# A change to a kernel

A Trainium2 kernel in Tile. Each change is traced through the code before it is run; then its result is given, and at the end why.

## The inputs

From the reference program:

~~~python
D_MODEL = 1024
BATCH = 1
SEQ = 1024
DEPTH = 1
DEC_BATCH = 8
DEC_SEQ = 4
PAST_LEN = 512
PAGE_SIZE = 128
MIX_WIDTH = D_MODEL
ATTN_WIDTH = MIX_WIDTH // 2
SSM_WIDTH = MIX_WIDTH - ATTN_WIDTH
HEAD_DIM = 64
N_HEADS = ATTN_WIDTH // HEAD_DIM
SSM_GROUP = 16
N_GROUPS = SSM_WIDTH // SSM_GROUP
STATE_DIM = 64
D_FF = 4 * D_MODEL
PLE_DIM = 256
Q_BLOCK = 128
IN_WIDTH = 3 * ATTN_WIDTH + N_HEADS + SSM_WIDTH
ALPHA = (2.0 * DEPTH) ** 0.25
BETA = (8.0 * DEPTH) ** -0.25
LN_EPS = 1e-5
FGATE_BIAS = 3.0
DT_MIN = 1e-3
DT_MAX = 1e-1
NEG_INF = -1e30
kernel_name = "fox_s5_parallel_heads_deepnorm_step"
~~~

The reference program's inputs, by name, type and shape:

~~~text
x_prompt: float32 [1, 1024, 1024]
x_sample: float32 [8, 4, 1024]
cache_k: float32 [1, 40, 128, 8, 64]
cache_v: float32 [1, 40, 128, 8, 64]
cache_logf: float32 [1, 40, 128, 8]
state_re: float32 [1, 8, 32, 64]
state_im: float32 [1, 8, 32, 64]
page_table: int32 [8, 4]
p_prompt: float32 [1, 1, 1024, 256]
p_sample: float32 [1, 8, 4, 256]
ln_in_g: float32 [1024]
ln_in_b: float32 [1024]
w_in: float32 [1, 1024, 2056]
b_f: float32 [1, 8]
lam_re: float32 [1, 32, 64]
lam_im: float32 [1, 32, 64]
log_dt: float32 [1, 32]
b_re: float32 [1, 32, 64, 16]
b_im: float32 [1, 32, 64, 16]
c_re: float32 [1, 32, 16, 64]
c_im: float32 [1, 32, 16, 64]
d_skip: float32 [1, 32, 16]
w_glu: float32 [1, 512, 512]
b_glu: float32 [1, 512]
w_out: float32 [1, 1024, 1024]
ln1_g: float32 [1, 1024]
ln1_b: float32 [1, 1024]
w_up: float32 [1, 1024, 4096]
w_down: float32 [1, 4096, 1024]
w_pe: float32 [1, 256, 1024]
w_pg: float32 [1, 1024, 1024]
b_pg: float32 [1, 1024]
ln2_g: float32 [1, 1024]
ln2_b: float32 [1, 1024]
~~~

## The kernel

This version passes the check below. Parts that the changes do not touch are left out, as marked.

~~~python
from contextlib import ExitStack
import numpy as np
import concourse.bass as bass
import concourse.tile as tile
from concourse import mybir
F32 = mybir.dt.float32
F32R = mybir.dt.float32r
I32 = mybir.dt.int32
U32 = mybir.dt.uint32
AF = mybir.ActivationFunctionType
ALU = mybir.AluOpType
AX = mybir.AxisListType
PSUM = bass.MemoryType.PSUM
DRAM = bass.MemoryType.DRAM
D = 1024
T = 1024
NS = 32
NT = T + NS
KD = D // 128
CH = NT // 3
HN = NT // 2
PC = NT // 4
H = 8
HD = 64
AW = 512
# ... lines 26 to 28 left out
NG = 32
GH = 16
FF = 4096
# ... lines 32 to 60 left out
def fox_s5_step(tc, a, o):
    nc = tc.nc
    V, S, G, PE, SY = nc.vector, nc.scalar, nc.gpsimd, nc.tensor, nc.sync
    ctx = ExitStack()
    def pool(name, bufs=1, stack=ctx, side="left", space=None):
# ... lines 66 to 69 left out
    def tt(e, out, x, y, op):
        e.tensor_tensor(out, x, y, op=op)
    def ts(e, out, x, s1, op0, s2=None, op1=None):
# ... lines 73 to 76 left out
    def stt(out, x, s, y, op0, op1):
        V.scalar_tensor_tensor(out=out, in0=x, scalar=s, in1=y, op0=op0, op1=op1)
    def f(x):
        return x.bitcast(F32)
    MUL, ADD, SUB, MAX, MIN = ALU.mult, ALU.add, ALU.subtract, ALU.max, ALU.min
    cp = pool("const")
    dp = pool("dram", space=DRAM)
    wp = pool("wts")
    cur = {}
    def psum(name, **bufs):
        if cur:
            cur["ctx"].close()
        cur["ctx"] = ExitStack()
        cur["pool"] = pool(name, stack=cur["ctx"], space=PSUM)
        cur["bufs"] = bufs
    def bank2(name, tag="w"):
        return cur["pool"].tile([128, 2, 512], F32, tag=tag, name=name, bufs=cur["bufs"][tag])
    def bank(name="x", tag="b"):
        return cur["pool"].tile([128, 512], F32, tag=tag, name=name, bufs=cur["bufs"][tag])
# ... lines 96 to 112 left out
    tiles = [(i * 128, 128) for i in range(8)] + [(T, NS)]
# ... lines 114 to 120 left out
        SY.dma_start(out=t, in_=vec.rearrange("(k p) -> p k", p=128))
# ... lines 122 to 124 left out
        SY.dma_start(out=t, in_=vec.rearrange("(o d) -> o d", o=1).broadcast_to([128, D]))
        return t
    def split(x, hi, lo, e=V):
        S.copy(hi, x)
        tt(e, lo, x, f(hi), SUB)
# ... lines 130 to 133 left out
    def load_w(ap, nk=8):
        raw = wp.tile([128, nk, 128], F32, tag="raw", name="raw", bufs=2)
        SY.dma_start(out=raw, in_=ap.rearrange("(k p) c -> p k c", p=128))
        hi = wp.tile([128, nk, 128], F32R, tag="whi", name="whi", bufs=2)
        lo = wp.tile([128, nk, 128], F32R, tag="wlo", name="wlo", bufs=2)
# ... lines 139 to 149 left out
    def dense(w, x, nk, n=CH, last=CH):
        p2, p1 = bank2("mm2"), bank("mm1")
        mm3([(p2[:, 0, :n], 0, n), (p2[:, 1, :n], n, n), (p1[:, :last], 2 * n, last)], w, x, nk)
        return p2[:, :, :n], p1[:, :last]
    def ln_norm(p, halves, r):
        st = p.tile([128, 2, 6], F32, tag="lnst", name="st", bufs=3)
# ... lines 156 to 158 left out
        V.bn_aggr(out=mv[:r], in_=st[:r])
# ... lines 160 to 169 left out
    with ExitStack() as st0:
        lp = pool("ln0", stack=st0, side="right")
        def load_x(i):
            t0, r = tiles[i]
            xt = lp.tile([128, D], F32, tag="x", name="xt", bufs=4)
# ... lines 175 to 177 left out
        def prep(i):
            xt = xts[i] if i < len(xts) else load_x(i)
# ... lines 180 to 185 left out
        SY.dma_start(out=ident, in_=a["consts"][:, IDENT:IDENT + 128])
        gr = lp.tile([16, 128], F32, name="gr")
# ... lines 188 to 192 left out
        for k in range(0, KD, 2):
            raw = wp.tile([128, 2, AW], F32, tag="raw", name="rawv", bufs=2)
# ... lines 195 to 199 left out
        ps = bank("psg", "f")
# ... lines 201 to 203 left out
        for i, (t0, r) in enumerate(tiles):
# ... lines 205 to 216 left out
            for k in range(0, KD, 4):
                x, hi, lo = (z[:, k:k + 4, :r] if z is hf else z[:, k:k + 4, t0:t0 + r] for z in (hf, hhi, hlo))
# ... lines 219 to 226 left out
            if thin:
                xx = lp.tile([128, KD, 2 * NS], F32R, name="xx")
# ... lines 229 to 249 left out
    SY.dma_start(out=cst[:, TRI:OM], in_=a["consts"][:, TRI:OM])
# ... lines 251 to 259 left out
    with ExitStack() as st1:
# ... lines 261 to 275 left out
        ps = flip()
# ... lines 277 to 281 left out
        SY.dma_start(out=ldt, in_=a["log_dt"].broadcast_to([128, NG]))
# ... lines 283 to 316 left out
        th, mg = small("th"), small("mg")
# ... lines 318 to 322 left out
        S.activation(out=sn, in_=thr, func=AF.Sin)
        S.activation(out=cs, in_=thr, func=AF.Abs)
        S.activation(out=cs, in_=cs, func=AF.Sin, scale=-1.0, bias=hpi)
# ... lines 326 to 370 left out
        p1, p2 = (sc.tile([128, 9, NG], F32, name=n) for n in ("p1", "p2"))
# ... lines 372 to 418 left out
        fr, fh, fl_ = (sc.tile([128, 16], F32, name=n) for n in ("fr", "fh_", "fl_"))
# ... lines 420 to 453 left out
        def operators(m):
# ... lines 455 to 490 left out
            for u in range(2):
                stt(ks[:, u, 0:16], cst[:, I16:I16 + 16], dsk[:, 2 * m + u:2 * m + u + 1], ks[:, u, 0:16], MUL, ADD)
# ... lines 493 to 501 left out
        def chunks(w):
            for c in range(3):
                ps = bank("mmc", ptag[0])[:, :CH]
                mm3([(ps, c * CH, CH)], w, (hhi, hlo), KD)
                yield c, ps
        u_t = {}
        def project_u(m):
# ... lines 509 to 512 left out
            for c, ps in chunks(w):
                n = min(CH, T - c * CH)
                x = ps[:, 0:n].rearrange("p (c l) -> p c l", l=L)
                S.copy(us[:, :, c * step:c * step + n // L].rearrange("p l c -> p c l"), x)
            S.copy(us[:, 4:8, NC:CB].rearrange("p t b -> p b t"),
# ... lines 518 to 524 left out
        def mixer(m):
            ut, q_, pt_, tp = u_t.pop(m), qt.pop(m), pts.pop(m), toep.pop(m)
            q4 = slice(4 * m, 4 * m + 4)
            xs = sp.tile([128, 4, 2, CB], F32, tag="xs", name="xs")
            for q in range(4):
# ... lines 530 to 536 left out
                S.copy(xs[:, q].rearrange("p r c -> p (r c)"), ps[:, 0:2 * CB])
# ... lines 538 to 546 left out
            tt(V, xb, xb, rb, SUB)
# ... lines 548 to 554 left out
            ga, gb = xa, xb
# ... lines 556 to 560 left out
            tt(V, hb, gb, si, MUL)
            tt(V, ra, ga, si, MUL)
            tt(V, rb, gb, co, MUL)
            for g2 in range(2):
                e = slice(g2 * 64, g2 * 64 + 64)
                tt(V, hs[0:64, :, g2, 1:], ha[e], hb[e], SUB)
# ... lines 567 to 592 left out
        SY.dma_start(out=idx, in_=pt32)
        pf = ep.tile([32, 128, H], F32, tag="e", name="pf")
        G.indirect_dma_start(out=pf.rearrange("n t h -> n (t h)"), out_offset=None,
                             in_=a["cache_logf"][0].rearrange("n t h -> n (t h)"),
                             in_offset=bass.IndirectOffsetOnAxis(ap=idx.bitcast(U32), axis=0))
# ... lines 598 to 602 left out
        SY.dma_start(out=c2[:, 0], in_=pfd.rearrange("b h t -> (b h) t"))
        G.memset(c2[:, 1], 1.0)
        pc = ep.tile([64, 512], F32, tag="e", name="pc")
        V.tensor_tensor_scan(out=pc, data0=c2[:, 1], data1=c2[:, 0], initial=0.0, op0=MUL, op1=ADD)
        SY.dma_start(out=pcd, in_=pc)
# ... lines 608 to 612 left out
        SY.dma_start(out=rawf, in_=w_in[:, 3 * AW:3 * AW + H].rearrange("(k p) c -> p k c", p=128))
# ... lines 614 to 616 left out
        tt(V, wf[:, :, 32:40], rawf, f(wf[:, :, 0:8]), SUB)
        bf = sc.tile([8, 1], F32, name="bf")
        SY.dma_start(out=bf, in_=a["b_f"].rearrange("o h -> h o"))
        fx = ep.tile([8, 3, CH], F32, tag="e", name="fx")
        for c in range(3):
            ps = bank("mmf", "b")[0:40, :CH]
            for k in range(KD):
                for i, x in enumerate((hhi, hlo)):
                    PE.matmul(ps, lhsT=wf[:, k], rhs=x[:, k, c * CH:(c + 1) * CH],
                              start=(k == 0 and i == 0), stop=(k == KD - 1 and i == 1))
            S.copy(fx[:, c], ps[32:40])
            stt(fx[:, c], ps[0:8], bf, fx[:, c], ADD, ADD)
        fxf = fx.rearrange("p c n -> p (c n)")
        ps = flip()
        for i, (t0, r) in enumerate(tiles):
# ... lines 632 to 635 left out
        S.copy(A[:, 0:64], ps[:, 0:64])
        S.copy(A[0:NS, 64:72], ps[0:NS, 64:72])
        S.activation(out=B, in_=A, func=AF.Abs)
        S.activation(out=B, in_=B, func=AF.Exp, scale=-1.0)
        ts(V, C, B, 1.0, ADD)
        S.activation(out=Dd, in_=C, func=AF.Ln)
        stt(B, C, 1.0, B, SUB, SUB)
        V.reciprocal(C, C)
        tt(V, B, B, C, MUL)
        tt(V, Dd, Dd, B, SUB)
        stt(A, A, 0.0, Dd, MIN, SUB)
        SY.dma_start(out=a["o_fp"].rearrange("(i p) h -> p i h", p=128),
                     in_=A[:, 0:64].rearrange("p (i h) -> p i h", h=8))
        SY.dma_start(out=a["o_fs"], in_=A[0:NS, 64:72])
        lf = ep.tile([8, NT], F32, tag="e", name="lf")
        for u in range(3):
# ... lines 652 to 659 left out
            S.copy(lf[:, u * 512:u * 512 + w_], ps[0:8, 0:w_])
        SY.dma_start(out=lfd.rearrange("b h t -> h b t"), in_=lf[:, T:NT].rearrange("p (b t) -> p b t", t=4))
# ... lines 662 to 664 left out
        V.tensor_tensor_scan(out=c_, data0=one, data1=lf[:, 0:T], initial=0.0, op0=MUL, op1=ADD)
        cx = ep.tile([128, T], F32R, tag="e", name="cx")
        S.copy(cx[0:8], c_)
        tt(V, cx[32:40], c_, f(cx[0:8]), SUB)
# ... lines 669 to 675 left out
        def project_k(m):
            w = load_w(w_in[:, AW + 128 * m:AW + 128 * (m + 1)])
            ke = ep.tile([128, NT], F32, tag="e", name="ke")
            for c, ps in chunks(w):
# ... lines 680 to 682 left out
                S.copy(ke[:, cs_], ps)
                V.tensor_copy(kh, ke[:, cs_])
                tt(V, kl, ke[:, cs_], f(kh), SUB)
                SY.dma_start(out=kkd[0, 128 * m:128 * m + 128, cs_], in_=f(kh))
                SY.dma_start(out=kkd[1, 128 * m:128 * m + 128, cs_], in_=f(kl))
            G.tensor_copy(ks_t[:, m], ke[:, T:NT])
            cs_ = slice(128 * m, 128 * m + 128)
            for u in range(3):
# ... lines 691 to 697 left out
                if u < 2:
                    S.copy(kt.rearrange("p i c -> p (i c)"), p2_)
                    SY.dma_start(out=a["o_kp"].rearrange("(i p) c -> p i c", p=128)[:, 4 * u:4 * u + 4, cs_], in_=kt)
                else:
                    kt = ep.tile([NS, 128], F32, tag="kts", name="kts", bufs=1)
                    S.copy(kt, p2_[0:NS, 0:128])
                    SY.dma_start(out=a["o_ks"][:, cs_], in_=kt)
        def project_q(m):
            w = load_w(w_in[:, 128 * m:128 * (m + 1)])
            for c, ps in chunks(w):
# ... lines 708 to 711 left out
                stt(ql, ps, -0.125, f(qh), MUL, SUB)
# ... lines 713 to 715 left out
        def last_states():
# ... lines 717 to 721 left out
            S.copy(so[:, 0:2].rearrange("p u c -> p (u c)"), ps[:, 0:256])
            S.copy(so[0:NG, 2], ps[0:NG, 256:384])
            for ri, nm in enumerate(("re", "im")):
                cs_ = slice(ri * 64, ri * 64 + 64)
                G.dma_start(out=a["o_s%ss" % nm].rearrange("(u b) g p -> (b g) u p", u=2), in_=so[:, 0:2, cs_])
# ... lines 727 to 738 left out
    psum("psB", s=3, t=2, o=1, f=2)
    ptag[0] = "f"
    qctx, actx, h1bctx, h1ctx, smctx, gctx = (ExitStack() for _ in range(6))
# ... lines 742 to 744 left out
    def slot(j, d=F32R):
# ... lines 746 to 759 left out
        SY.dma_start(out=f(qb[0:64]), in_=qd[1, hs_, 0:T])
        SY.dma_start(out=f(kb[0:64]), in_=kkd[0, hs_, 0:T])
        SY.dma_start(out=f(qb[64:68]), in_=cad[h, 0:4])
        SY.dma_start(out=f(kb[64:68]), in_=cad[h, 4:8])
# ... lines 764 to 766 left out
        SY.dma_start(out=vs_[h], in_=vd[0:T].rearrange("(i p) c -> p i c", p=128)[:, :, h * 64:h * 64 + 64])
    def weights(h):
        qa, qb, ka, kb = ins_.pop(h)
        nm = ap_.tile([128, 8], F32, tag="nm", name="nm")
        for i in range(8):
# ... lines 772 to 774 left out
            ss = []
            if nb == 2:
                nm1 = ap_.tile([128, 1], F32, tag="nm1", name="nm1")
            for c in range(nb):
                ps = bank("ss", "s")[:, 0:n]
# ... lines 780 to 782 left out
                ss.append(ps)
# ... lines 784 to 789 left out
            for c, ps in enumerate(ss):
# ... lines 791 to 793 left out
            yield
    def values(h):
        hs_ = slice(h * 64, h * 64 + 64)
        vr = vs_.pop(h)
        vv = ap_.tile([128, 8, 2, HD], F32R, tag="vv", name="vv")
        V.tensor_copy(vv[:, :, 0], vr)
        tt(G, vv[:, :, 1], vr, f(vv[:, :, 0]), SUB)
        for u in range(2):
            po = bank("po", "o")
            for j in range(4 * u + 4):
                i0 = max(j, 4 * u)
                n = 512 * (u + 1) - 128 * i0
                t = bank("tw", "t")[:, 0:n]
# ... lines 807 to 811 left out
                S.copy(pe, t)
                V.tensor_copy(ph, pe)
                tt(G, pl, pe, f(ph), SUB)
# ... lines 815 to 818 left out
                yield
            ol = ap_.tile([64, 512], F32, tag="ol", name="ol", bufs=1)
            S.copy(ol, po[64:128])
# ... lines 822 to 825 left out
    def fill(t):
        bgt[1] += t
        while bg and bgt[0] < bgt[1]:
            x = next(bg[0], None)
            if x is None:
                bg.pop(0)
            else:
                bgt[0] += x
    def sample(bp):
        def page():
            t = bp.tile([128, AW], F32, tag="pg", name="pg", bufs=6)
            i, z = todo.pop(0)
            if z == "cache_k":
                pvs[i] = SY.value_load(idr[0:1, i:i + 1], min_val=0, max_val=a["cache_k"].shape[1] - 1)
            pv = pvs[i] if z == "cache_k" else pvs.pop(i)
            SY.dma_start(out=t, in_=a[z][0][bass.DynSlice(pv, 1)].rearrange("n t h d -> (n t) (h d)"))
            pages.append(t)
        st = slot(0, F32)
        qbd = st[:, 0:1024].rearrange("p (b k c) -> p b k c", b=8, k=4)
        om_c, vsm = st[:, 1024:1536], st[0:NS, 1536:2048]
        SY.dma_start(out=om_c, in_=a["consts"][:, OM:END])
        SY.dma_start(out=vsm, in_=vd[T:NT])
        idr = bp.tile([1, 32], I32, name="idr", bufs=1)
        SY.dma_start(out=idr, in_=pt32.rearrange("n w -> w n"))
        st = slot(1, F32)
        cc, nc_ = st[0:64, 0:516], st[0:64, 516:1032]
        p, pT = st[:, 1032:1548], st[:, 1548:2060].rearrange("p (g c) -> p g c", g=4)
        SY.dma_start(out=cc[:, 0:512], in_=pcd)
        l4 = bp.tile([64, 2, 4], F32, name="l4", bufs=1)
        SY.dma_start(out=l4[:, 0], in_=lfd.rearrange("b h t -> (b h) t"))
        G.memset(l4[:, 1], 1.0)
        V.tensor_tensor_scan(out=cc[:, 512:516], data0=l4[:, 1], data1=l4[:, 0], initial=0.0, op0=MUL, op1=ADD)
# ... lines 858 to 867 left out
        for _ in range(6 - 1):
            page()
        yield 0.0
        for half in range(2):
            sel = cst[0:64, SEL + half * 128:SEL + half * 128 + 128]
            ps = bank("ssm", "f")
            PE.matmul(ps, lhsT=sel, rhs=nc_[:, 0:512], start=True, stop=False, skip_group_check=True)
            for g in range(4):
                kT = slot(2 + g % 2, F32)[:, 0:2048].rearrange("p (a b c) -> p a b c", a=4, b=4)
                for b4 in range(4):
                    kp = pages.pop(0)
                    if todo:
                        page()
                    t = bank("tk", "f").rearrange("p (k c) -> p k c", k=4)
# ... lines 882 to 885 left out
                    else:
                        S.copy(kT[:, b4], t)
                    yield 0.45
# ... lines 889 to 893 left out
                yield 0.95
            pn = bank("ssn", "f")[:, 0:8]
            PE.matmul(pn[:, 4:8], lhsT=sel, rhs=cc[:, 512:516], start=True, stop=False, skip_group_check=True)
            PE.matmul(pn[:, 0:4], lhsT=sel, rhs=nc_[:, 512:516], start=False, stop=False, skip_group_check=True)
            for b4 in range(4):
                rows = slice(b4 * 32, b4 * 32 + 32)
                b = half * 4 + b4
                for hp_ in range(4):
                    last = hp_ == 3 and b4 == 3
                    PE.matmul(pn[rows, 0:4], lhsT=qbd[:, b, hp_], rhs=ks_t[:, hp_, 4 * b:4 * b + 4], start=False,
                              stop=last, tile_position=(0, b4 * 32), skip_group_check=True)
            yield 0.9
# ... lines 906 to 910 left out
            stt(p[:, 512:516], pn[:, 0:4], cq1, cst[:, NM:NM + 4], ADD, ADD)
            nm = bp.tile([128, 1], F32, tag="nm", name="nm")
            V.tensor_reduce(out=nm, in_=p, axis=AX.X, op=MAX, negate=True)
# ... lines 914 to 917 left out
            yield 0.0
            t = bank("tpp", "f")
            for g in range(4):
                PE.transpose(t[:, g * 128:g * 128 + 128], p[:, g * 128:g * 128 + 128], ident)
            S.copy(pT.rearrange("p g c -> p (g c)"), t)
# ... lines 923 to 925 left out
            t = bank("tpe", "f")
            PE.transpose(t[0:32, 0:128], pe.rearrange("p b t -> p (b t)"), ident)
            pnT = bp.tile([32, 128], F32, tag="pnT", name="pnT")
            S.copy(pnT, t[0:32, 0:128])
            yield 0.6
            po = bank("po", "f")
            for g in range(5):
                vps = [pages.pop(0) for b4 in range(4)] if g < 4 else [vsm] * 4
# ... lines 934 to 937 left out
                for _ in range(4):
                    if todo:
                        page()
                yield 0.95
            om = bp.tile([128, AW], F32, tag="om", name="om", bufs=1)
            tt(V, om, po, om_c, MUL)
            t = bank("tpo", "f")
# ... lines 945 to 947 left out
            yield 0.3
            S.copy(oT[:, :, half * 16:half * 16 + 16], t[:, 0:64].rearrange("p (k c) -> p k c", k=4))
        SY.dma_start(out=mixd[0:AW, T:NT].rearrange("(k p) c -> p k c", p=128), in_=oT)
# ... lines 951 to 954 left out
    gp.tile([128, NT], F32, tag="mo", name="mo")
    def load_y(m):
# ... lines 957 to 963 left out
        ys.append(t)
    def glu():
        def load_g(m):
            raw, hi, lo = (wp.tile([128, 4, 256], d, tag=t, name=t, bufs=2)
                           for t, d in (("raw", F32), ("whi", F32R), ("wlo", F32R)))
            SY.dma_start(out=raw, in_=a["w_glu"][0][:, 256 * m:256 * m + 256].rearrange("(k p) c -> p k c", p=128))
            split(raw, hi, lo, V)
            return hi, lo
        w = [load_g(0), load_g(1)]
        yield 0.0
        y = []
        for m in range(4):
            if m % 2 == 0:
                sl = [slot(m + j).rearrange("p (m n) -> p m n", m=2) for j in range(2)]
            y.append([x[:, m % 2] for x in sl])
            split(ys[m], *y[m])
            yield 0.0
        for m in range(4):
            hi, lo = (x[:, :, m % 2 * 128:m % 2 * 128 + 128] for x in w[m // 2])
# ... lines 983 to 985 left out
            pgs = [bank("mmg", t) for t in "ffo"] if m == 0 else [None] * 3
            for k in range(4 if m == 0 else 0):
                for (c0, n), ps in zip(cuts, pgs):
                    for i, (wt, xt) in enumerate(((hi, 0), (hi, 1), (lo, 0))):
                        PE.matmul(ps[:, :n], lhsT=wt[:, k], rhs=y[k][xt][:, c0:c0 + n], start=(k == 0 and i == 0), stop=(k == 3 and i == 2))
                yield 1.39
            for (c0, n), ps in zip(cuts, pgs):
                if m:
                    ps = bank("mmg", "f")
                    for k in range(4):
                        for i, (wt, xt) in enumerate(((hi, 0), (hi, 1), (lo, 0))):
                            PE.matmul(ps[:, :n], lhsT=wt[:, k], rhs=y[k][xt][:, c0:c0 + n], start=(k == 0 and i == 0), stop=(k == 3 and i == 2))
                S.activation(out=sg[:, c0:c0 + n], in_=ps[:, :n], func=AF.Tanh, scale=0.5, bias=bglu[:, m:m + 1])
                yield 1.85 if m else 0.0
            ts(V, sg, sg, 0.5, MUL, 0.5, ADD)
            mo = gp.tile([128, NT], F32, tag="mo", name="mo")
# ... lines 1002 to 1004 left out
            tt(V, mo[:, T:NT].rearrange("p (b t) -> p b t", t=4), yv[:, NC:CB, 4:8], sv[:, NC:CB, 4:8], MUL)
# ... lines 1006 to 1008 left out
    def steps(n):
        for _ in range(n):
            next(ahead, None)
# ... lines 1012 to 1027 left out
    for h in range(H - 1):
        for j, _ in enumerate(values(h)):
# ... lines 1030 to 1037 left out
    for j in range(4):
        next(vals)
# ... lines 1040 to 1047 left out
    def load_wo(k, p, q, e=V):
        hi, lo = (p.tile([128, D], F32R, name=f"wo{n}{k}") for n in "hl")
        raw = q.tile([128, D], F32, tag="raw" if q is wp else "z", name="rawo", bufs=2 if q is wp else 3)
        SY.dma_start(out=raw, in_=a["w_out"][0][k * 128:(k + 1) * 128])
        split(raw, hi, lo, e)
        wo[k] = hi, lo
# ... lines 1054 to 1058 left out
    def load_mx(i):
        mx = wp.tile([128, KD, 128], F32, tag="raw", name="mx", bufs=2)
        t0, r = tiles[i]
        SY.dma_start(out=mx[:, 4:8, :r], in_=mixv[:, 4:8, t0:t0 + r])
        return mx, [wp.tile([128, KD, 128], F32R, tag=t, name=t, bufs=2) for t in ("whi", "wlo")]
    def half(i, k0):
        t0, r = tiles[i]
        if k0:
            mxs[i] = load_mx(i)
            pss[i] = [bank("pso", t) for t in ("ss", "so")[order.index(i) % 2]]
        mx, (mh_, ml_) = mxs[i]
        ks_ = slice(k0, k0 + 4)
        S.copy(mh_[:, ks_, :r], mx[:, ks_, :r])
        lo = mh_[:, ks_, r:2 * r] if t0 == T else ml_[:, ks_, :r]
        tt(V, lo, mx[:, ks_, :r], f(mh_[:, ks_, :r]), SUB)
        for k in range(k0, k0 + 4):
            for c, ps in enumerate(pss[i]):
                cs_ = slice(c * 512, (c + 1) * 512)
                for j, (x, w) in enumerate(((mh_, wo[k][0]), (mh_, wo[k][1]), (ml_, wo[k][0]))):
# ... lines 1078 to 1084 left out
            yield
    rbs = {}
    def load_rb(i, rb=None):
        t0, r = tiles[i]
        if t0 < T:
            rb = wop.tile([128, 4, 128], F32, tag="rb", name="rb", bufs=2) if rb is None else rb
# ... lines 1091 to 1094 left out
    def load_at(i):
        t0, r = tiles[i]
        mx = mxs[i][0]
        SY.dma_start(out=mx[:, 0:4, :r], in_=mixv[:, 0:4, t0:t0 + r])
        if t0 < T:
            rb = rbs.pop(i)
# ... lines 1101 to 1104 left out
    t = bank("trl", "t")[0:64, 0:128]
    PE.transpose(t, rl.rearrange("p h i -> p (h i)"), ident)
    rlt = ap_.tile([64, 128], F32, name="rlt", bufs=1)
    S.copy(rlt, t)
    SY.dma_start(out=rld.rearrange("h (i c) -> (h i) c", c=128), in_=rlt)
# ... lines 1110 to 1112 left out
    for j, _ in enumerate(vals):
        if j % 2:
            next(ssm, None)
# ... lines 1116 to 1119 left out
    for k in range(4):
        load_wo(k, wop, op, V)
        next(ssm, None)
        fill(.5)
    for _ in ssm:
# ... lines 1125 to 1127 left out
    ub = {(kh, 0): [h1p.tile([128, 4, HN], F32R, name=f"u{n}{kh}") for n in "hl"] for kh in range(2)}
    pend = []
    def gate(w, th, tag):
        pss = []
        for c in range(2):
            ps = bank("mmg", tag)[:, 0:PC]
            for k in range(KD):
                xh, xl = (x[:, k % 4, c * PC:(c + 1) * PC] for x in ub[k // 4, th])
                for n, (wt, xt) in enumerate(((w[0], xh), (w[0], xl), (w[1], xh))):
                    PE.matmul(ps, lhsT=wt[:, k], rhs=xt, start=(k == 0 and n == 0), stop=(k == KD - 1 and n == 2))
            pss.append(ps)
        return pss
    def finish():
        z, t0, r = pend.pop(0)
        u_ = op.tile([128, KD, 128], F32, tag="u", name="u", bufs=1)
        for c in range(2):
            pt_ = bank("psh", "t").rearrange("p (k c) -> p k c", k=4)
# ... lines 1145 to 1153 left out
        for kh in range(2):
            for th, lo, hi in ((0, t0, min(t0 + r, HN)), (1, max(t0, HN), t0 + r)):
                if lo < hi:
                    x = u_[:, 4 * kh:4 * kh + 4, lo - t0:hi - t0]
                    uh, ul = (z[:, :, lo - HN * th:hi - HN * th] for z in ub[kh, th])
                    V.tensor_copy(uh, x)
                    tt(V, ul, x, f(uh), SUB)
    for n, i in enumerate(order):
        t0, r = tiles[i]
        ht = op.tile([128, D], F32, tag="ht", name="ht")
        SY.dma_start(out=ht[:r], in_=hd[t0:t0 + r])
        if 0 < n < 8:
            x = order[n + 1]
            for _ in half(x, 4):
# ... lines 1168 to 1170 left out
        for _ in half(i, 0):
            fill(.5)
        if i == 3:
            fill(1e9)
            ub.update({(kh, 1): [slot(2 - 2 * kh + j)[:, 0:4 * HN].rearrange("p (k n) -> p k n", k=4) for j in range(2)]
                       for kh in range(2)})
        z = op.tile([128, D], F32, tag="z", name="z", bufs=3)
        for c, ps in enumerate(pss.pop(i)):
            cs_ = slice(c * 512, (c + 1) * 512)
            if t0 == T:
                fold(z[:r, cs_], ps, op)
            stt(z[:r, cs_], ht[:r, cs_], ALPHA, z[:r, cs_] if t0 == T else ps[:r], MUL, ADD)
        nb, rs = ln_norm(op, [z[:r, :512], z[:r, 512:]], r)
        S.activation(out=z[:r], in_=z[:r], func=AF.Identity, scale=rs[:r], bias=nb[:r])
        pend.append((z, t0, r))
        if n == 8:
            finish()
            wg = [load_w(a["w_pg"][0][:, 128 * m:128 * m + 128]) for m in range(2)]
            psg = [gate(wg[m], 0, "fs"[m]) for m in range(2)]
        if len(pend) > 1:
            finish()
    while pend:
        finish()
# ... lines 1194 to 1200 stand in the diff
    with ExitStack() as st1:
        pp = pool("gate", stack=st1)
        def load_we(m):
            raw, hi, lo = (pp.tile([128, 2, 128], d, tag=n, name=n, bufs=2) for n, d in (("wer", F32), ("weh", F32R), ("wel", F32R)))
            SY.dma_start(out=raw, in_=a["w_pe"][0][:, 128 * m:128 * m + 128].rearrange("(k p) c -> p k c", p=128))
            split(raw, hi, lo)
            return hi, lo
        pet = [pp.tile([128, 2, NT], F32R, name=f"pet{n}") for n in "hl"]
        def embed():
            praw = [wp.tile([128, 4, 256], F32, tag="raw", name="praw", bufs=2) for j in range(2)]
            ps_ = pp.tile([NS, 256], F32, name="ps_")
            for j in range(2):
                SY.dma_start(out=praw[j], in_=a["p_prompt"][0, 0].rearrange("(i p) c -> p i c", p=128)[:, 4 * j:4 * j + 4])
            SY.dma_start(out=ps_, in_=a["p_sample"][0].rearrange("b t d -> (b t) d"))
            for u in range(3):
                c0, n = u * 512, min(512, NT - u * 512)
                for k in range(2):
                    ps = bank("pspt", "s")[:, 0:n]
                    for i, (t0, r) in enumerate(tiles[4 * u:4 * u + 4]):
                        x = praw[u][:, i] if u < 2 else ps_
                        PE.transpose(ps[:, i * 128:i * 128 + r], x[:r, k * 128:k * 128 + 128], ident[:r, :r])
                    split(ps, *(x[:, k, c0:c0 + n] for x in pet))
        for m in range(8):
            w = load_w(a["w_pg"][0][:, 128 * m:128 * m + 128]) if m > 1 else wg[m]
            if m < 4:
                x, y = [pp.tile([128, 2, HN], F32, tag=f"x{j}", name="x") for j in range(2)]
            sg = pp.tile([128, NT], F32, tag="sg", name="sgp", bufs=2)
            for th in range(2):
                for c, ps in enumerate(psg[m] if m < 2 and not th else gate(w, th, "ftfsfs"[2 * min(m, 2) + th])):
                    S.activation(out=sg[:, th * HN + c * PC:th * HN + (c + 1) * PC], in_=ps, func=AF.Sigmoid, bias=bpg[:, m:m + 1])
# ... lines 1231 to 1233 left out
            for z in range(4):
                ps = bank("mme", "otts"[z])[:, 0:PC]
                mm3([(ps, z * PC, PC)], we, pet, 2)
                g = sg[:, z * PC:(z + 1) * PC]
                tt(V, g, ps, g, MUL)
            h1 = pp.tile([128, 2, HN], F32, tag="h1", name="h1t", bufs=1)
            for th in range(2):
                uh, ul = ub[m // 4, th]
                tt(G, h1[:, th], f(uh[:, m % 4]), f(ul[:, m % 4]), ADD)
            stt(sg, h1.rearrange("p a n -> p (a n)"), ALPHA, sg, MUL, ADD)
            G.dma_start(out=accd[m], in_=sg)
            if m < 4:
                k = m
                for th in range(2):
                    for kh, z in enumerate((x, y)):
                        uh, ul = ub[kh, th]
                        tt(G, z[:, th], f(uh[:, k]), f(ul[:, k]), ADD)
                x11, x12, x21, x22 = x[:, 0], x[:, 1], y[:, 0], y[:, 1]
                tt(G, x11, x12, x11, SUB)
                tt(G, x12, x22, x12, SUB)
                tt(G, x22, x22, x11, SUB)
                tt(G, x21, x21, x22, SUB)
                for t, (hi, lo) in zip((x11, x22, x12, x21), (tb[j] for j in range(4))):
                    split(t, hi[:, k], lo[:, k])
    h1bctx.close()
    def sums(p, x11, x12, x21, x22, n):
        s1, s2, s3, s4 = (p.tile([128, 4 if p is up_ else n, 128], F32, tag=f"s{j}", name="s")[:, 0:n] for j in range(4))
        tt(G, s1, x21, x22, ADD)
        tt(G, s2, s1, x11, SUB)
        tt(G, s3, x11, x21, SUB)
        tt(G, s4, x12, s2, SUB)
        return s1, s2, s3, s4
    def ring(p, x, n, bufs, e=V):
        x_ = p.tile([128, 2, 4 if p is up_ else n, 128], F32R, tag="a", name="a", bufs=bufs)[:, :, 0:n]
        split(x, x_[:, 0], x_[:, 1], e)
        return x_[:, 0], x_[:, 1]
    def wraw():
        return (wp.tile([128, 8, 128], d, tag=t, name=t, bufs=2)
                for t, d in (("raw", F32), ("whi", F32R), ("wlo", F32R)))
    def product(ps, w, x, n, start):
# ... lines 1274 to 1322 stand in the diff
        raw, hi, lo = wraw()
        for j, z in enumerate((2 * gr, 2 * gr + NP_)):
            for dh in range(2):
                d0 = (4 * dh + m) * 128
                SY.dma_start(out=q(raw, j, dh),
                             in_=a["w_down"][0][z * 128:z * 128 + 256, d0:d0 + 128].rearrange("(k p) c -> p k c", p=128))
        return raw, hi, lo
# ... lines 1330 to 1338 stand in the diff
    with ExitStack() as st1:
# ... lines 1340 to 1387 stand in the diff
                    evac(n)
# ... lines 1389 to 1418 stand in the diff
    pacc.update({m: pap.tile([128, 8, HN], F32, name=f"pacc{m}") for m in (2, 3, 1)})
    acc = [pacc[m % 4][:, P2 + m // 4 * 2:P4 + m // 4 * 2].rearrange("p a n -> p (a n)") for m in range(KD)]
    def combine(m):
        x = pacc[m]
# ... lines 1423 to 1455 stand in the diff
        if m < 2:
# ... lines 1457 to 1467 stand in the diff
        late, zs = [], []
        for c0, c1, ts_ in ((792, NT, (7, 8)), (HN, 792, (5, 6)), (256, HN, (2, 3, 4)), (0, 256, (0, 1))):
            th = c0 // HN
            pst = [bank2("psf") for i in ts_]
            st = [lp.tile([128, 2, 6], F32, tag=f"st{n}", name="st") for n in range(len(ts_))]
            def transposes(k):
                for i, ps, x in zip(ts_, pst, st):
                    t0, r = tiles[i]
                    PE.transpose(ps[:r, k // 4, (k % 4) * 128:(k % 4) * 128 + 128], acc[k][:, t0:t0 + r], ident)
                    if k % 4 == 3:
                        V.bn_stats(out=x[:r, k // 4, :], in_=ps[:r, k // 4])
            ms = (0, 4, 1, 5, 2, 6, 3, 7) if c1 == NT else range(KD)
            mst = ExitStack()
            if c1 == NT:
                mst.enter_context(tc.manual_schedule(engines={mybir.EngineType.DVE}))
            for n, m in enumerate(ms):
                ps = bank("mml")[:, :c1 - c0]
                for fh in range(2):
                    w, x = ws[m % 4][m // 4][fh], xs_[th][fh]
                    for k in range(2):
                        for j, (wt, xt) in enumerate(((w[0], x[0]), (w[0], x[1]), (w[1], x[0]))):
                            PE.matmul(ps, lhsT=wt[:, k], rhs=xt[:, k, c0 - th * HN:c1 - th * HN],
                                      start=(fh + k + j == 0), stop=(fh + k == 2 and j == 2))
                o = acc[m][:, c0:c1]
                tt(V, o, ps, o, ADD)
                if c1 == NT and ms[n] + 1 in range(2, 4):
# ... lines 1494 to 1498 left out
            mst.close()
            nr = []
            for i, x in zip(ts_, st):
                r = tiles[i][1]
                mv, rs, nb = (lp.tile([128, n], F32, tag=f"{t}{i % 3}", name=t) for t, n in (("mv", 2), ("rs", 1), ("nb", 1)))
                V.bn_aggr(out=mv[:r], in_=x[:r])
                ts(V, rs[:r], mv[:r, 1:2], EPS, ADD)
                tt(G, rs[:r], rs[:r], mh[:r], ALU.pow)
                if c0:
                    stt(nb[:r], mv[:r, 0:1], -1.0, rs[:r], MUL, MUL)
                else:
                    ts(V, nb[:r], mv[:r, 0:1], -1.0, MUL)
                nr.append((nb, rs))
            for g in late:
                g()
# ... lines 1514 to 1520 stand in the diff
                        d = slice(512 * h, 512 * h + 512)
                        S.activation(out=z[:r, d], in_=ps[:r, h], func=AF.Identity, scale=rs[:r], bias=nb[:r])
                    def affine(z=z, o=o, r=r):
                        for h in range(2):
                            d = slice(512 * h, 512 * h + 512)
                            tt(V, z[:r, d], z[:r, d], g_b[:r, d], MUL)
                            tt(G, z[:r, d], z[:r, d], b_b[:r, d], ADD)
                        SY.dma_start(out=o, in_=z[:r])
                    late.append(affine)
                    continue
                for h in range(2):
                    d = slice(512 * h, 512 * h + 512)
                    stt(z[:r, d], ps[:r, h], nb[:r], g_b[:r, d], ADD, MUL)
                    zs.append((z[:r, d], rs[:r], b_b[:r, d], o[:, d]))
            if c0 == 0:
                for n, (z, rs, b, o) in enumerate(zs):
# ... lines 1537 to 1539 left out
                    else:
                        stt(z, z, rs, b, MUL, ADD)
# ... lines 1542 to 1550 left out
_OUTS = [("o_yp", (T, D), (1, T, D)), ("o_ys", (NS, D), (8, 4, D)),
# ... lines 1552 to 1555 left out
def kernel(**inputs):
# ... lines 1557 to 1560 left out
    for name in _INS + ["consts"]:
# ... lines 1562 to 1565 left out
        a[name] = nc.dram_tensor(f"in_{name}_dram", x.shape, mybir.dt.from_np(x.dtype), kind="ExternalInput").ap()
    for name, shape, _ in _OUTS:
        a[name] = nc.dram_tensor(f"out_{name}_dram", shape, F32, kind="ExternalOutput").ap()
# ... lines 1569 to 1571 left out
    return tuple(np.asarray(r.results[0][f"out_{name}_dram"]).reshape(out) for name, _, out in _OUTS)
~~~

## The check

Each version is built for the chip and then run in the instruction-level simulator with its race detector on. The run must end, and the outputs must be finite and agree with the reference within bounds. A version can fail by a data race, a semaphore race, a deadlock, NaN or inf, wrong values, a read of memory that it has not written, or a refusal by the build. The simulator fills memory that was never written with NaN and refuses most reads of bytes that still belong to an earlier tile. Tile gives a tile its slot at its first write; tiles of one tag take their slots in the order in which the code first writes them, while other ready work may be reordered; a deadlock over slots is found when the kernel is built.

## Change 1, to the kernel above

~~~diff
--- before.py
+++ after.py
@@ -1194,7 +1194,7 @@
     woctx.close()
     smctx.close()
     accd = [dp.tile([128, NT], F32, name=f"accd{i}") for i in range(KD)]
-    gd = [dp.tile([256, NT], F32, name=f"gd{i}") for i in range(FF // 256)]
+    gd = [dp.tile([128, 7 if i < FF // 512 - 1 else 4, 2, HN], F32, name=f"gd{i}") for i in range(FF // 512)]
     tctx = ExitStack()
     tp_ = pool("comb", stack=tctx, side="right")
     tb = {j: [tp_.tile([128, 4, HN], F32R, name=f"t{n}{j}") for n in "hl"] for j in (3, 0, 1, 2)}
@@ -1274,49 +1274,27 @@
         for k in range(n):
             for j, (wt, xt) in enumerate(((w[0], x[0]), (w[0], x[1]), (w[1], x[0]))):
                 for p in range(2):
-                    PE.matmul(ps[p][:, :PC], lhsT=wt[:, k], rhs=xt[:, k, p * PC:(p + 1) * PC],
+                    PE.matmul(ps[:, p, :PC], lhsT=wt[:, k], rhs=xt[:, k, p * PC:(p + 1) * PC],
                               start=(start and k == 0 and j == 0), stop=(k == n - 1 and j == 2), skip_group_check=True)
-    psum("psU", a=2, c=2, b=4)
+    psum("psU", a=1, c=1, b=2)
     xs_ = (ub[0, 0], tb[1], ub[1, 0], tb[0], tb[2], ub[1, 1], tb[3])
     NP_ = FF // 256
     NG_ = NP_ // 2
     P1, P6, P7, P5, P2, P3, P4, P8 = range(8)
     pacc, gn = {}, [0]
     dnctx = ExitStack()
-    def gslot(shape):
-        n = gn[0] % 3
+    def xslot():
+        n = (6, 7, 0, 1, 8, 9, 2, 3, 10, 11, 4, 5)[gn[0] % 12]
         gn[0] += 1
-        return dn.tile(shape, F32, tag=f"g{n}", name="g")
-    def put(x, e=V):
-        xx = dn.tile([128, 2, 2, HN], F32R, tag="x", name="x", bufs=8)
-        split(x, xx[:, 0], xx[:, 1], e)
-        return xx[:, 0], xx[:, 1]
-    def gload(gr):
-        res = []
-        for z in (gr, gr + NG_):
-            g = gslot([128, 2, NT])
-            SY.dma_start(out=g, in_=gd[z].rearrange("(k p) t -> p k t", p=128))
-            res += [g[:, :, 0:HN], g[:, :, HN:NT]]
-        return res
-    def gprep(xs_, x11, x12, x21, x22):
-        xs_[P1] = put(x11)
+        return dn.tile([128, 2, 2, HN], F32R, tag=f"x{n}", name="x")
+    def put(gr, c):
+        xx = xslot()
+        SY.dma_start(out=f(xx[:, 1]), in_=gd[gr][:, c])
         yield
-        tt(G, x11, x12, x11, SUB)
-        xs_[P2] = put(x21)
-        yield
-        xs_[P3] = put(x22)
-        yield
-        xs_[P5] = put(x11)
-        tt(G, x12, x22, x12, SUB)
-        yield
-        xs_[P7] = put(x12, V)
-        tt(G, x22, x22, x11, SUB)
-        yield
-        xs_[P6] = put(x22)
-        tt(G, x21, x21, x22, SUB)
-        yield
-        xs_[P4] = put(x21, V)
-        yield
+        S.copy(xx[:, 0], f(xx[:, 1]))
+        tt(V, xx[:, 1], f(xx[:, 1]), f(xx[:, 0]), SUB)
+        yield xx[:, 0], xx[:, 1]
+    PO = (P1, P2, P3, P5, P7, P6, P4)
     def q(x, fh, dh):
         return x.rearrange("p (f k h) c -> p f k h c", f=2, k=2)[:, fh, :, dh]
     def dload(gr, m):
@@ -1330,9 +1308,10 @@
     def accload(m):
         for u in range(2):
             SY.dma_start(out=pacc[m][:, P2 + 2 * u:P4 + 2 * u], in_=accd[m + 4 * u].rearrange("p (a n) -> p a n", a=2))
-    def dsums(p, w, bufs):
+    def dsums(p, w, bufs, ss=None):
         raw, hi, lo = w
-        ss = sums(p, q(raw, 0, 0), q(raw, 1, 0), q(raw, 0, 1), q(raw, 1, 1), 2)
+        if ss is None:
+            ss = sums(p, q(raw, 0, 0), q(raw, 1, 0), q(raw, 0, 1), q(raw, 1, 1), 2)
         s1, s2, s3, s4 = (ring(p, x, 2, bufs, G) for x in ss)
         x11, x12, x22 = ((q(hi, fh, dh), q(lo, fh, dh)) for fh, dh in ((0, 0), (1, 0), (1, 1)))
         return (P1, x11), (P2, x12), (P3, s4), (P5, s1), (P7, s3), (P6, s2), (P4, x22)
@@ -1340,48 +1319,65 @@
         up_ = pool("up", stack=st1)
         for i in range(NP_):
             r0, hi, lo = wraw()
-            tl = lambda n: [up_.tile([128, PC], F32, tag=f"{n}{p}", name=n) for p in range(2)]
-            ca, cb = (up_.tile([128, NT], F32, tag=n, name=n) for n in ("ca", "cb"))
-            p1, p5, u2, v = (tl(n) for n in ("p1", "p5", "u2", "v"))
+            p1, p5, u2, v = (up_.tile([128, HN], F32, tag=n, name=n) for n in ("p1", "p5", "u2", "v"))
+            c4, e4 = (up_.tile([128, 4, HN], F32, tag=n, name=n) for n in ("c4", "e4"))
             r1 = up_.tile([128, KD, 128], F32, tag="raw", name="raw1", bufs=2)
             for z, raw in ((i, r0), (i + NP_, r1)):
                 SY.dma_start(out=raw, in_=a["w_up"][0][:, z * 128:z * 128 + 128].rearrange("(k p) c -> p k c", p=128))
             split(r0, hi, lo)
             s1, s2, s3, s4 = sums(up_, r0[:, 0:4], r0[:, 4:8], r1[:, 0:4], r1[:, 4:8], 4)
-            s2, s1, s3, s4, x22 = (ring(up_, x, 4, 7) for x in (s2, s1, s3, s4, r1[:, 4:8]))
+            s2, s1, s3, s4, x22 = (ring(up_, x, 4, 5) for x in (s2, s1, s3, s4, r1[:, 4:8]))
             ws = [(hi[:, 0:4], lo[:, 0:4]), s2, (hi[:, 4:8], lo[:, 4:8]), s1, s3, s4, x22]
-            last = i == NP_ - 1
-            pa, pb, pc = ([bank(n, n[1]) for p in range(2)] for n in ("pa", "pb", "pc"))
-            at = lambda x, h, p: x[:, h * HN + p * PC:h * HN + (p + 1) * PC]
+            last, direct = i == NP_ - 1, i >= NP_ - 2
+            pa, pb, pc = (bank2(n, n[1]) for n in ("pa", "pb", "pc"))
+            x12, x11, x21, x22 = (c4[:, j] for j in range(4))
+            sq = lambda x: S.activation(out=x, in_=x, func=AF.Square)
+            relu = lambda o, x: S.activation(out=o, in_=x, func=AF.Relu)
+            def pv_(x):
+                return x.rearrange("p (a n) -> p a n", a=2)
             def evac(n):
-                for p in range(2):
-                    if n == 0:
-                        S.copy(p1[p], pa[p][:, :PC])
-                    elif n == 1:
-                        tt(V, u2[p], pb[p][:, :PC], p1[p], ADD)
-                    elif n == 2:
-                        S.copy(at(ca, 0, p), pa[p][:, :PC])
-                    elif n == 3:
-                        S.copy(p5[p], pc[p][:, :PC])
-                    elif n == 4:
-                        tt(V, v[p], pb[p][:, :PC], p1[p], ADD)
-                        tt(G, at(cb, 1, p), v[p], p5[p], ADD)
-                    elif n == 5:
-                        tt(V, at(ca, 1, p), pc[p][:, :PC], u2[p], ADD)
-                    else:
-                        tt(V, at(cb, 0, p), (pd if last else pb)[p][:, :PC], (v if last else p1)[p], ADD)
+                if n == 0:
+                    S.copy(pv_(p1), pa[:, :, :PC])
+                elif n == 1:
+                    tt(V, pv_(u2), pb[:, :, :PC], pv_(p1), ADD)
+                elif n == 2:
+                    relu(pv_(x11), pa[:, :, :PC])
+                elif n == 3:
+                    S.copy(pv_(p5), pc[:, :, :PC])
+                elif n == 4:
+                    tt(V, pv_(v), pb[:, :, :PC], pv_(p1), ADD)
+                    tt(G, x22, v, p5, ADD)
+                elif n == 5:
+                    tt(V, pv_(x12), pc[:, :, :PC], pv_(u2), ADD)
+                else:
+                    tt(V, pv_(x21), (pd if last else pb)[:, :, :PC], pv_(v if last else p1), ADD)
             def square(h):
-                z, c = ((i, ca), (i + NP_, cb))[h]
-                stt(c, c, 0.0, c, MAX, MUL)
-                return (SY if last else G).dma_start(out=gd[z // 2][z % 2 * 128:z % 2 * 128 + 128], in_=c)
+                if h == 0:
+                    relu(x22, x22)
+                    sq(x22)
+                    relu(x12, x12)
+                    sq(c4[:, 0:2])
+                    if not direct:
+                        tt(V, e4[:, 0], x12, x11, SUB)
+                        tt(V, e4[:, 1], x22, x12, SUB)
+                        tt(V, e4[:, 2], x22, e4[:, 0], SUB)
+                    return
+                relu(x21, x21)
+                sq(x21)
+                if direct:
+                    return (SY if last else G).dma_start(out=gd[i // 2][:, :, i % 2], in_=c4)
+                G.dma_start(out=gd[i // 2][:, 0:3, i % 2], in_=c4[:, 1:4])
+                tt(V, e4[:, 3], x21, e4[:, 2], SUB)
+                G.dma_start(out=gd[i // 2][:, 3:7, i % 2], in_=e4)
             if not last:
                 for n in (0, 2, 1, 3, 4, 5, 6) if i == 0 else (0, 1, 3, 2, 4, 5, 6):
                     product((pa, pb, pa, pc, pb, pc, pb)[n], ws[n], xs_[n], 4, n in (0, 1, 3))
                     evac(n)
-                square(0)
+                    if n == 5:
+                        square(0)
                 square(1)
                 continue
-            pd = [bank("pb", "b") for p in range(2)]
+            pd = bank2("pb", "b")
             for n in (3, 0, 1, 2, 4, 5, 6):
                 product((pa, pb, pa, pc, pb, pc, pd)[n], ws[n], xs_[n], 4, n in (0, 1, 3, 6))
                 if n < 4:
@@ -1389,30 +1385,31 @@
             tctx.close()
             h1ctx.close()
             dn = pool("down", stack=dnctx, side="right")
-            for n in (2, 0, 1):
-                dn.tile([128, 2, NT], F32, tag=f"g{n}", name="g")
-            for n in range(4):
-                dn.tile([128, 2, 2, HN], F32R, tag="x", name="x", bufs=8)
             pacc[0] = dn.tile([128, 4 * L * CB], F32, name="pacc0")[:, 0:8 * HN].rearrange("p (j n) -> p j n", j=8)
+            for n in range(12):
+                dn.tile([128, 2, 2, HN], F32R, tag=f"x{n}", name="x")
+            w, w1 = dload(0, 0), dload(0, 1)
+            st = [put(0, c) for c in range(7)]
+            for x in st:
+                next(x)
             xs_ = {}
-            st = gprep(xs_, *gload(0))
-            w, w1 = dload(0, 0), dload(0, 1)
+            accload(0)
             with tc.manual_schedule(engines={mybir.EngineType.Activation, mybir.EngineType.DVE}):
-                for c in "pp4pwp5sap6pbp":
+                for c in "ppwspp4pp5ap6b":
                     if c == "p":
-                        next(st)
+                        xs_[PO[len(xs_)]] = next(st.pop(0))
                     elif c == "w":
                         split(*w)
+                        ss = sums(up_, *(q(w[0], fh, dh) for fh, dh in ((0, 0), (1, 0), (0, 1), (1, 1))), 2)
                     elif c == "s":
-                        ws = dsums(up_, w, 7)
+                        ws = dsums(up_, w, 5, ss)
                     elif c == "a":
-                        tc.keep_in_program_order(square(0))
-                        accload(0)
+                        square(0)
                     elif c == "b":
                         tc.keep_in_program_order(square(1))
                     else:
                         evac(int(c))
-    psum("psD", b=8)
+    psum("psD", b=4)
     dctx = ExitStack()
     dw = pool("downw", stack=dctx)
     pap = pool("pacc", stack=dctx)
@@ -1423,33 +1420,41 @@
         for n, (o, z) in enumerate(((P6, P1), (P2, P1), (P3, P5), (P7, P6), (P3, P6), (P4, P7), (P8, P5), (P8, P7))):
             tt((V, G, G, V, V, V, G, G)[n], x[:, o], x[:, o], x[:, z], ADD)
     for gr in range(NG_ - 1):
-        if gr:
-            xs_ = {}
-            with tc.issue_after(ins):
-                for _ in gprep(xs_, *gload(gr)):
-                    pass
+        st = [put(gr + 1, c) for c in (range(7) if gr < NG_ - 2 else (0, 3, 1, 2))]
+        ahead_, nx = [], []
+        def nload():
+            if st:
+                next(st[0])
+                ahead_.append(st.pop(0))
+        def nput():
+            if ahead_:
+                nx.append(next(ahead_.pop(0)))
         for m in range(4):
             if gr or m:
                 w = dload(gr, m) if gr or m > 1 else w1
                 if gr == 0:
                     accload(m)
                 split(*w)
-                ws = dsums(dw, w, 8)
-                if gr == 0 and m == 1:
-                    ins = [i for i in nc.cur_bb.bb.instructions if i.engine == mybir.EngineType.Pool][-1]
-            for j, w in ws:
-                ps = [bank("pd") for p in range(2)]
+                ws = dsums(dw, w, 4)
+            for _ in range((2, 2, 1, 0)[m]):
+                nload()
+            for n, (j, w) in enumerate(ws):
+                ps = bank2("pd", "b")
                 product(ps, w, xs_[j], 2, True)
-                for p in range(2):
-                    o = pacc[m][:, j, p * PC:(p + 1) * PC]
-                    if gr == 0 and j < P2:
-                        S.copy(o, ps[p][:, :PC])
-                    else:
-                        tt(V, o, ps[p][:, :PC], o, ADD)
+                o = pacc[m][:, j].rearrange("p (a n) -> p a n", a=2)
+                if gr == 0 and j < P2:
+                    S.copy(o, ps[:, :, :PC])
+                else:
+                    tt(V, o, ps[:, :, :PC], o, ADD)
+                if m == 3 and n < 2:
+                    nload()
+                if n in (3, 5):
+                    nput()
             if gr == NG_ - 2 and m < 2:
                 combine(m)
-    x11, x12, x21, x22 = gload(NG_ - 1)
-    xs_ = {th: (put(x), put(y)) for th, x, y in ((1, x12, x22), (0, x11, x21))}
+        while ahead_:
+            nput()
+        xs_ = dict(zip(PO, nx)) if gr < NG_ - 2 else {1: nx[0:2], 0: nx[2:4]}
     ws = []
     for m in range(4):
         raw, hi, lo = dload(NG_ - 1, m)
@@ -1457,11 +1462,11 @@
             split(raw, hi, lo)
             ws.append([[(q(hi, fh, dh), q(lo, fh, dh)) for fh in range(2)] for dh in range(2)])
         else:
-            ws.append([[ring(dw, q(raw, fh, dh), 2, 8, G if m == 3 else V) for fh in range(2)] for dh in range(2)])
+            ws.append([[ring(dw, q(raw, fh, dh), 2, 4, G if m == 3 else V) for fh in range(2)] for dh in range(2)])
     psum("psL", w=3, b=2)
     with ExitStack() as st1:
         lp = pool("ln2", 2, stack=st1)
-        gb = gslot([128, 2, NT])
+        gb = f(xslot()).rearrange("p a k n -> p (a k n)")[:, 0:2 * D].rearrange("p (a n) -> p a n", a=2)
         for j, x in enumerate((a["ln2_g"][0], a["ln2_b"][0])):
             SY.dma_start(out=gb[:, j, 0:D], in_=x.rearrange("(o d) -> o d", o=1).broadcast_to([128, D]))
         g_b, b_b = gb[:, 0, 0:D], gb[:, 1, 0:D]
@@ -1514,7 +1519,7 @@
             late = []
             for i, ps, (nb, rs) in zip(ts_, pst, nr):
                 t0, r = tiles[i]
-                z = dn.tile([128, 2, 2, HN], F32, tag="x", name="z", bufs=8).rearrange("p a k n -> p (a k n)")[:, 0:D]
+                z = f(xslot()).rearrange("p a k n -> p (a k n)")[:, 0:D]
                 o = tok_rows(a["o_yp"], a["o_ys"], t0, r)
                 if c0:
                     for h in range(2):
~~~

### Trace

1. The diff, hunk by hunk.
   - `gd`: 16 DRAM tiles [256, NT] become 8 tiles [128, 7 or 4, 2, HN]; FF // 512 = 8, and the last has 4 slots.
   - `product`: the output becomes `ps[:, p, :PC]`, one two-bank tile. `psU` goes from a=2,c=2,b=4 to a=1,c=1,b=2.
   - `gslot`, `gload`, `gprep` go; `xslot` with 12 tags and a two-step `put` come; `PO` names the order.
   - `dsums` takes `ss`.
   - The up loop gets `c4`, `e4`, HN-wide temporaries, ring bufs 5, Square and Relu on ScalarE, and sums written to DRAM.
   - The transition gets a new string, new `dn` allocations and `psD` b=4.
   - The down loop gets prefetch with `nload` and `nput`. The tail takes `gb` and `z` from `xslot`.

2. Sizes. NT = 1056, HN = 528, PC = 264. `bank2` is [128, 2, 512] F32, 4096 bytes, two banks. In `psU`, a + c + 2b = 4 tiles, 8 banks. `psD` b=4 gives 8. `psL` w=3, b=2 gives 6+2 = 8. Each matmul of `product` writes 264 columns inside one bank. The tags `n[1]` of "pa","pb","pc" are a, b, c, and `bank2("pb", "b")` passes tag b. `ps[:, :, :PC]` is [128, 2, 264], matching `pv_(p1)`. This closes.

3. Does an accumulation group lose its partial sums? Not-last order is 0,1,3,2,4,5,6 with start in (0,1,3). Product 0 starts pa, evac copies p1 and product 2 adds onto pa: P1+P2 gives x11. Product 1 starts pb, u2 = pb+p1; product 4 adds onto pb, v = pb+p1; product 6 adds onto pb, and x21 = pb + p1. Product 3 starts pc, p5 copies it; product 5 adds, x12 = pc+u2. The flags match the old ones. For the last trip, pd starts at 6 and x21 = pd + v. The allocation pb is the first b slot and pd the second. Each `p` bank is cleared by its own first matmul. Sound.

4. The old result was x*max(x,0) = relu(x)². The new one: x11 gets Relu at evac 2; x12, x22 and x21 get relu in `square`. c4 order is x12, x11, x21, x22. In `square(0)`: `relu(x22, x22); sq(x22)`; relu(x12); `sq(c4[:, 0:2])` squares x12 and x11. All are relu squared once. Is x11 ready in every order? Evac 2 precedes 5 in all orders. x22 is written on GpSimd at evac 4, before `square(0)`.

5. Do the sums match? Old: x11 -> P1; x11 := x12-x11 (S1); P2 = x21; P3 = x22; P5 = S1; x12 := x22-x12 (P7); x22 := x22 - S1 (P6); x21 := x21 - P6 (P4). New: e4[0] = x12-x11 = P5; e4[1] = x22-x12 = P7; e4[2] = x22-e4[0] = P6; e4[3] = x21-e4[2] = P4. DRAM slots 0:3 hold c4[1:4] = x11, x21, x22 = P1, P2, P3, then P5, P7, P6, P4. `PO = (P1, P2, P3, P5, P7, P6, P4)` agrees.

6. The direct group: i = 14, 15 go to gd[7], 4 slots, `gd[i // 2][:, :, i % 2]` as [128, 4, HN] from c4: x12, x11, x21, x22. The final put order is (0, 3, 1, 2): x12, x22, x11, x21. `{1: nx[0:2], 0: nx[2:4]}` matches the old {1: (x12, x22), 0: (x11, x21)}. The old z pairing: i went to gd[z//2] row block z%2 and i+16 to gd[8+z//2]; x11 was its first half. ca half 0 was evac 2, half 1 evac 5: x11, x12. cb half 0 was evac 6 (x21), half 1 evac 4 (x22). Same.

7. Is `direct` consistent with the slot count? i >= 14 gives gd[7]; `FF // 512 - 1` = 7, so gd[7] has 4 slots. Group 6 (i = 12, 13) has 7. In the down loop gr runs 0..6 and st loads gr+1 up to 7, where range(7) holds if gr < 6, so gr = 6 uses the 4-slot list. Good.

8. Slots for x. The ring cycles 12 tags, each bufs 1 by the pool default. Allocation by `xslot` is cyclic, so group 0 takes entries 0..6, group 1 takes 7..13, wrapping to reuse entries 0 and 1 (P1, P2 of group 0), group 2 14..20, and so on. A put for the next group that reuses P1's slot must wait for P1's last read in m = 3. Where is it issued? Loads: m=0 two, m=1 two, m=2 one, total 5, filling entries 7..11, free. At m=3, `n < 2` gives `nload()` after products n=0 and n=1. The order of ws is P1, P2, P3, P5, P7, P6, P4. So after product n=0 (P1 last read) entry 12 is written over P1, after n=1 entry 13 over P2. Correct, no cycle. For group 0, xs is held by 0..6. In group 1, it occupies 7..13, and the next loads 14..18 take positions 2..6, which group 0 released. Then 19 reuses position 7 = P1 of group 1 after n=0. Consistent.

9. Number of nputs: per m two, at n in (3, 5). m=0: nload twice, nput twice; m=1 two; m=2 one load and the second nput finds nothing; m=3 two, n=3 and 5. Seven in all; for gr = 6, four. `zip(PO, nx)` takes seven. `next(ahead_.pop(0))` returns the second yield, the pair. The DMA is at the first yield. `xx[:, 1]` is written first by DMA as f(); S.copy writes hi, then lo is updated in place, exact position by position. xx shape [128,2,2,HN] and `gd[gr][:, c]` is [128, 2, HN]. Fine.

10. Transition string "ppwspp4pp5ap6b": p's count is 2+2+2+1 = 7. `PO[len(xs_)]` is evaluated as the subscript after the right side; len is unchanged by next, so it is correct. Does the in-order ScalarE/VectorE sequence deadlock? The puts load gd[0], written by i = 0, 1, long done. `s` needs ss from `w`, which comes before. `ring` with e=G: split uses S.copy on hi and G for lo. Ring "a" bufs 5 in up_: five rings of the last i's weights (s2, s1, s3, s4, x22) fill all five. `dsums` makes four new rings, each waiting for release of an old one. They reuse s1 (product 3), s2 (1), s3 (4), s4 (5) in order. The new hi copies on ScalarE in program order come at `s`, before evac 4, 5, 6.

11. Does that block? Products were issued in order 3,0,1,2,4,5,6, all before this point, on PE. Does product 4 or 5 wait on an evac that follows? Product 4 writes pb, after evac 1; product 5 writes pc, after evac 3; product 6 writes pd. Evacs 0..3 were issued in the loop before. So products 4 and 5 need no later ScalarE work, and the rings s3 and s4 release. No cycle.

12. `ss` in `sums(up_, ...)` uses tags s0..s3, written on GpSimd. Each earlier s tile is released after the splits of the last i. `w = dload(0, 0)` uses wraw tags bufs 2: raw, whi, wlo. dload 0 and dload 1 take hi/lo slots; the last i's hi/lo (ws[0], ws[2]) occupies one slot of whi. `w1`'s hi is first written in m=1 of the down loop, later. w's hi takes the slot of i = 14. Closed.

13. `square(0)` and `square(1)` at i = 15 in manual schedule. `a` after 5: relu x22 needs G's add from evac 4. GpSimd code order: ring's subtractions (4) precede, each needing ScalarE hi copies before. Then `tt(G, x22, v, p5)`. The s sums precede. No cycle. `keep_in_program_order(square(1))` receives the DMA instruction, returned since direct is true. The old `a` passed square(0)'s; now it returns None and is not passed.

14. PE stage order: `accload(0)` now precedes the manual block; pacc[0] is in dn, previously allocated after the x tiles. accd[m] was written by `G.dma_start(out=accd[m], in_=sg)` and Tile tracks it. Writes P2..: `pacc[m][:, P2 + 2 * u:P4 + 2 * u]` slots 4..7; P1, P6, P7, P5 take S.copy at gr 0. The index range holds.

15. xs_ during the last up product: `xs_ = (ub[0,0], tb[1], ...)` is replaced by `xs_ = {}` after all seven products are issued. `dn` is opened after `tctx.close()` and `h1ctx.close()`, which free tb and ub, read by the last products. Could the first puts deadlock? The x-tiles' first lines `dn.tile(...)` for 12 tags only declare layout; slots come at first write. `put(0, 0)` writes positions that may overlap tb/ub and waits for PE reads. Puts on ScalarE come before evac 6, four of them before evac 4 and six before evac 5: product 6 reads xs_[6] = tb[3], product 4 tb[2], product 5 ub[1,1]. If an x slot overlies tb[3], its put must wait for product 6, which needs only pd. As no product waits on a later evac (step 11), no cycle. 

16. Space in dn: old g 3 × 8448 = 25344, x 8 × 8448 = 67584, total 92928. New 12 × 8448 = 101376, growth 8448. Offsetting: up rings "a" each 2*4*128*4 = 4096 bytes, 7 to 5 saves 8192; up temporaries: old ca, cb 8448, four pairs of 264 floats, 8448; new p1..v 4 × 2112 = 8448, c4 and e4 2 × 8448 = 16896. Net up: +8448 - 8192 = +256. So while up and dn are both open, growth is 256 + 8448 = 8704 bytes. In the down phase: the ring in dw [128,2,2,128] is 2048 bytes, 8 to 4 bufs saves 8192, dn +8448: +256. The totals cannot be formed since other pools are hidden. Risk remains in the transition, where the 12 x tiles coexist with up_.

17. The ring in dw at 4 bufs in the down loop: `dsums` makes four rings, s1..s4, each held until its own product of this m is done. The next m's dsums writes its rings in order s1, s2, s3, s4, and this m's rings come free in the order of their use, P3:s4, P5:s1, P7:s3, P6:s2. The products of m precede in code and need only their PSUM banks, freed by ScalarE copies or VectorE adds. Ring waits by m+1 do not block those unless ScalarE executes a waiting hi copy before a gr=0 PSUM evac; the scheduler allocates slots only when ready. At the last group: m = 2, 3 (the ring branch) make 4 rings each: 2 halves × 2 = 4 per m. The printed condition before `split(raw, hi, lo)` is omitted; wraw bufs 2 implies m < 2 splits in place and m = 2, 3 use rings: 8 rings, all held in ws until the products of the psL loop!

18. Are eight rings needed at once? Old bufs was 8, exactly the 4+4 demand. With 4, m = 3's rings wait for m = 2's release. `ws[m % 4][m // 4]` is read for m in (0,4,1,5,2,6,3,7) in the first chunk and again in every later chunk. So the m = 2 ring is read in the last chunk, while m = 3's ring is read in the first chunk. That would be a cycle: ring 5 waits for the chunk-4 products, and PE reaches them only after chunk-1 products need ring 5.

19. Does the size of the ring account for it? `ring` allocates `[128, 2, 4 if p is up_ else n, 128]` with x of n=2: one tile per `q(raw, fh, dh)`, for four (fh, dh). Two m give 8 tiles. If the hidden condition read `m < 3`, m=2 would need a third whi slot with bufs 2, equally unavailable; `G if m == 3 else V` in the ring branch shows m other than 3 also takes it. Hence at least two m use rings, at least 8 tiles with bufs 4. A tile's fifth first write waits for reads that follow it in code.

20. Weighing. The PSUM, index and slot-cycle checks close, and space is undecided. The ring of four under eight simultaneously live weight tiles is certain on every schedule, found as the slots are assigned at build. Forecast: a slot deadlock at the final group.

Verdict before the run: it deadlocks (chance of passing: 10 in 100).

### Result

The version deadlocked.

~~~text
DeadlockException: Deadlock detected!
Tile a_16170 (needed by I-16171, InstTensorCopy from kernel.py::128) is waiting for a slot of tag 'a' (without tag= or offset=, a tile's tag is its name) of pool 'downw' (bufs=4); all of that tag's slots are held by a_16151, a_16154, a_16157, a_16160.
If the tiles on a line above must be live at the same time, raise bufs= for their tag or give some of them another tag.
  line 1574, in kernel: with tile.TileContext(nc, schedule_with_timeline_sim=True) as tc:
~~~

## Trying a fix

Steps 17 to 19 found it: tag 'a' of pool 'downw' has bufs=4, the tail needs eight rings. The four holders are likely m = 2's and a_16170 likely m = 3's first, waiting in split's S.copy, I-16171. One x slot, 8448 bytes, can hold m = 3's four pairs, 8192 bytes.

~~~diff
--- before.py
+++ after.py
@@ -1463,5 +1463,11 @@
             ws.append([[(q(hi, fh, dh), q(lo, fh, dh)) for fh in range(2)] for dh in range(2)])
         else:
-            ws.append([[ring(dw, q(raw, fh, dh), 2, 4, G if m == 3 else V) for fh in range(2)] for dh in range(2)])
+            if m == 3:
+                x = xslot().rearrange("p a k n -> p (a k n)")[:, 0:2048].rearrange("p (j h k c) -> p j h k c", j=4, h=2, k=2)
+                for j in range(4):
+                    split(q(raw, j % 2, j // 2), x[:, j, 0], x[:, j, 1], G)
+                ws.append([[(x[:, 2 * dh + fh, 0], x[:, 2 * dh + fh, 1]) for fh in range(2)] for dh in range(2)])
+            else:
+                ws.append([[ring(dw, q(raw, fh, dh), 2, 4, V) for fh in range(2)] for dh in range(2)])
     psum("psL", w=3, b=2)
     with ExitStack() as st1:
~~~

The pool 'downw' then serves only four live tail rings, and no byte is added. Weights take xslot entry 53, gb 54, and the nine z tiles 55 to 63. Entry 53 replaces group 5's P4. Entries 61 to 63 replace inputs 49 to 51, whose last matmuls precede those z writes in code. The hidden branch condition and a later space or value fault remain the risks. Chance of passing: 82 in 100.

The patched version passed the check.

The run confirms that the four-slot ring suffices once m = 3 has its weights in one x slot, and that the pools still fit; the patched version was not run on a chip. The patch cures the fault and keeps the change. It also moves `gb` to entry 54, so `gb` waits for group 6's P1 instead of group 5's P4. The "hidden branch condition" named as a risk before the run is not hidden: the kernel prints `if m < 2:`.

## Why change 1 failed

The deciding rule is Tile's: a new tile of a tag needs a free slot, and a slot comes free only after the last use of its tile. `ws` is read again in each of the four ranges (c0, c1), so its tiles stay live together. Before the change the tag had 8 slots, exactly the 4 + 4 that m = 2 and m = 3 ask for.

On a chip. The build stops while the instructions are being ordered, so no program exists and nothing reaches a chip.

The trace in hindsight. The forecast was right, and by the true cause. Steps 17 and 18 decided it. Two statements are corrected here. Step 3 gives 0,1,3,2,4,5,6 as the order of every trip but the last; the first trip, i == 0, runs 0,2,1,3,4,5,6, which keeps product 2 behind product 0 and changes nothing in the conclusion. Step 17 says "The printed condition before `split(raw, hi, lo)` is omitted"; the kernel prints `if m < 2:` there, so m = 2 and m = 3 take the rings outright. Step 19's "If the hidden condition read `m < 3`" answers a doubt that the code does not leave. The byte sums of step 16, the seven puts of steps 9 and 10 and the slot cycle of step 8 recount correctly. The space doubt of step 16 is settled by the patched version, which passes with the same pools.

To carry over. When a change lowers bufs of a tag that several loops share, count the live tiles at each call site, the final one too: tiles kept in a list and read on every later pass need one slot each.
